# A change to a kernel

A Trainium2 kernel in raw Bass. Each change is traced through the code before it is run; then its result is given, and at the end why.

## The inputs

From the reference program:

~~~python
D_MODEL = 1024
BATCH = 1
SEQ = 256
DEPTH = 2
HEAD_DIM = 64
GROUP_W = D_MODEL // 4
MIX_W = 4 * GROUP_W
DIFF_HEADS = GROUP_W // HEAD_DIM
DIFF_QK_DIM = HEAD_DIM // 2
CONV_W = GROUP_W
CONV_KERNEL = 31
GMLP_HEADS = GROUP_W // HEAD_DIM
GMLP_W = GROUP_W
CHUNK = 128
FOX_HEADS = GROUP_W // HEAD_DIM
FOX_W = GROUP_W
D_FF = ((8 * D_MODEL // 3 + 127) // 128) * 128
Q_BLOCK = 128
N_MOD = 9
EPS = 1e-6
NEG_INF = -1e30
DIFF_Q0 = 0
DIFF_K0 = DIFF_Q0 + DIFF_HEADS * 2 * DIFF_QK_DIM
DIFF_V0 = DIFF_K0 + DIFF_HEADS * 2 * DIFF_QK_DIM
CONV0 = DIFF_V0 + DIFF_HEADS * HEAD_DIM
GMLP0 = CONV0 + 2 * CONV_W
FOX_Q0 = GMLP0 + 2 * GMLP_W
FOX_K0 = FOX_Q0 + FOX_W
FOX_V0 = FOX_K0 + FOX_W
FOX_F0 = FOX_V0 + FOX_W
IN_COLS = FOX_F0 + FOX_HEADS
HG_HEADS = 4
HG_DK = 128
HG_DV = 128
HG_WIDTH = HG_HEADS * HG_DK
HG_CHUNK = 64
AT_HEADS = 8
AT_KV_HEADS = 2
AT_HEAD_DIM = 64
AT_WIDTH = AT_HEADS * AT_HEAD_DIM
AT_KV_WIDTH = AT_KV_HEADS * AT_HEAD_DIM
WINDOW = 128
ATT_BLOCK = 128
def setup_inputs(seed=0):
    out = dict(first_inputs(seed))
    for name, value in second_inputs(seed + 1).items():
        if name != "x":
            out[name + "_2"] = value
    return out
def setup_inputs(seed=0):
    import zlib
    import numpy as np
    out = dict(_drawn_inputs(seed))
    spreads = {}
    factors = {'diff_qk_g': 5.321,
     'diff_out_g': 3.071,
     'conv_b': 4.621,
     'conv_norm_g': 3.65,
     'conv_norm_b': 8.0,
     'gmlp_norm_g': 7.01,
     'gmlp_norm_b': 8.0,
     'fox_qk_g': 8.0}
    for name, (base, spread) in spreads.items():
        noise = np.random.default_rng([zlib.crc32(name.encode()), seed]).standard_normal(out[name].shape)
        drawn = base * np.exp(spread * noise) if base else spread * noise
        out[name] = __import__('jax').numpy.asarray(drawn.astype(out[name].dtype))
    for name, factor in factors.items():
        out[name] = (out[name] * factor).astype(out[name].dtype)
    return out
~~~

## The kernel

This version passes the check below. Parts that the changes do not touch are left out, as marked.

~~~python
from contextlib import ExitStack
import concourse.bass as bass
from concourse import mybir
ALU = mybir.AluOpType
ACT = mybir.ActivationFunctionType
AX = mybir.AxisListType
F32 = mybir.dt.float32
F32R = mybir.dt.float32r
BF16 = mybir.dt.bfloat16
I32 = mybir.dt.int32
U8 = mybir.dt.uint8
P = 128
EPS = 1e-6
NEG = -1e30
GELU_A = 0.044715
GELU_B = -2.0 * 0.7978845608028654
LAM_INIT = (0.8 - 0.6, 0.8 - 0.6 * 0.7408182206817179)
MAGIC = 1597463007.0
PARTS = ("ffn", "mix", "ffn")
SUBS = 12
# ... lines 21 to 23 left out
        self.eng, self.sem, self.k = eng, sem, 0
# ... lines 25 to 28 left out
def program(nc, x, c, ada_w, ada_b, norm_g, ffn1_w_in, ffn1_w_out, ffn2_w_in, ffn2_w_out, w_in, w_out,
# ... lines 30 to 33 left out
    LAYERS, D, NADA = ada_w.shape
    S = x.shape[1]
    KC = D // P
    DFF = ffn1_w_out.shape[1]
    GROUPS = DFF // 256
    UNIT = 2048
# ... lines 40 to 45 left out
    with ExitStack() as ctx:
# ... lines 47 to 49 left out
        raw = sb("raw", [P, 3, UNIT])
        whi = sb("whi", [P, 3, UNIT], F32R)
        wlo = sb("wlo", [P, 3, UNIT], F32R)
# ... lines 53 to 60 left out
        gate = sb("gate", [P, 2, D])
        ssq = sb("ssq", [P, 4])
        psq = sb("psq", [P, 4])
        rstat = sb("rstat", [P, 2, 4])
        pstat = sb("pstat", [P, 2, 4])
        ident = sb("ident", [P, P])
# ... lines 67 to 72 left out
        ones_row = sb("ones_row", [P, P])
        zerow = sb("zerow", [P, P], BF16)
        amask = sb("amask", [P, 384])
        hmask = sb("hmask", [P, 8, P], U8)
        epsc = sb("epsc", [P, 1])
        prm = sb("prm", [P, 256])
        condT = sb("condT", [P, 3, KC])
        foxg = sb("foxg", [P, 4])
        diffg = sb("diffg", [P, 4])
        dog = sb("dog", [P, 2])
        fb = sb("fb", [4, 2])
        sinkb = sb("sinkb", [P, 16])
        lamb = sb("lamb", [P, 12])
        lbt = sb("lbt", [P, 6, 4])
        la = sb("la", [P, 2, 4])
        l1 = sb("l1", [P, 2, 4])
# ... lines 89 to 96 left out
        ARENA = 14912
        arena = sb("arena", [P, ARENA])
# ... lines 99 to 101 left out
        nrm = side[:, 2560:3328].rearrange("p (a b) -> p a b", a=3)
# ... lines 103 to 125 left out
        acc = c1(3072)
# ... lines 127 to 131 left out
        sel = c1(4, P)
        c1.at = ARENA - 1024
        wsT = c1(8, P)
        adaf = arena[:, 3072:9216].rearrange("p (a b) -> p a b", a=3)
        accg = arena[:, 9216:10240]
        adag = arena[:, 5120:6144]
        T0 = 3072 + 2048 + 5632
# ... lines 139 to 146 stand in the diff
        HC = c2(4, S)
        HV = c2(2, 512)
        AQ = c2(4, S)
        AK = c2(S)
        AV = c2(2, P)
        GA = c2(16, S)
        AT = c2(12, P)
        wmask = c2(384)
        dist = c2(384)
        iot2 = arena[:, 0:384].bitcast(I32)
# ... lines 157 to 161 left out
        ps = ctx.enter_context(nc.psum_tensor("ps", [P, 8, 512], F32))
        ACC, PVB, XT, HT, MB = 2, 5, 6, 6, 7
        def sem(name):
            return ctx.enter_context(nc.semaphore(name))
        raw_loaded = [sem(f"raw_loaded{i}") for i in range(3)]
        hi_done, lo_done, unit_used = sem("hi_done"), sem("lo_done"), sem("unit_used")
        x_loaded, c_loaded, out_stored = sem("x_loaded"), sem("c_loaded"), sem("out_stored")
        stage_loaded, smalls_loaded = sem("stage_loaded"), sem("smalls_loaded")
        ada0_loaded = [sem(f"ada0_loaded{i}") for i in range(3)]
        ada0_used = sem("ada0_used")
        adag_loaded, adag_used = sem("adag_loaded"), sem("adag_used")
        adam_loaded = [sem(f"adam_loaded{i}") for i in range(2)]
        adam_used = sem("adam_used")
        acc_zeroed, acc_init, accg_init = sem("acc_zeroed"), sem("acc_init"), sem("accg_init")
        mod_summed, mod_read = sem("mod_summed"), sem("mod_read")
# ... lines 177 to 184 stand in the diff
        acc_done, h_ready, sq_ready, ysq_ready = sem("acc_done"), sem("h_ready"), sem("sq_ready"), sem("ysq_ready")
        xs_ready, xt_done, xh_ready, x_ready = sem("xs_ready"), sem("xt_done"), sem("xh_ready"), sem("x_ready")
        rest_done, minus_ready = sem("rest_done"), sem("minus_ready")
        gu_ready, sig_ready = sem("gu_ready"), sem("sig_ready")
        prod_ready, h32_ready = sem("prod_ready"), sem("h32_ready")
        ht_done, hidh_ready, hid_ready = sem("ht_done"), sem("hidh_ready"), sem("hid_ready")
        tail_turned, tail_hidh, tail_hid = sem("tail_turned"), sem("tail_hidh"), sem("tail_hid")
        diag_ready, diag_used = sem("diag_ready"), sem("diag_used")
        ms_ready, y_ready = sem("ms_ready"), sem("y_ready")
        z_copied = [sem("z_copied0"), sem("z_copied1")]
# ... lines 195 to 217 left out
        class Layer:
# ... lines 219 to 222 left out
            def unit(self, k, i=0):
                return self.u0 + k + 3 * i
# ... lines 225 to 228 left out
            def ffn(self, j):
# ... lines 230 to 256 left out
        stage_rows = [
# ... lines 258 to 263 left out
        STAGES, STAGE_ROWS = len(stage_rows), (22, 124)
        CB, CG, CN, HLB, HGN, CW = 0, 4, 8, 12, 20, P
        def everywhere(a, n=P):
            return a.partition_broadcast(n)
        smalls = [(foxg[64 * r:64 * r + 64, :], fox_qk_g.rearrange("l t d -> d (l t)")) for r in range(2)]
# ... lines 269 to 278 left out
        SMALLS = len(smalls)
# ... lines 280 to 290 left out
        def _(sp):
            with nc.allow_non_contiguous_dma(reason="a thousand elements, one a partition"):
                sp.dma_start(condT[:, 0, :], c.rearrange("b (m p) -> p (b m)", p=P)).then_inc(c_loaded, 16)
            ada0 = ada_w[0].rearrange("(c p) n -> c p n", p=P)
            for k in range(KC):
                if k >= 3:
                    sp.wait_ge(ada0_used, k - 2)
                sp.dma_start(adaf[:, k % 3], ada0[k, :, 0:2048]).then_inc(ada0_loaded[k % 3], 16)
            def load(L, k, pieces, i=0):
                sp.wait_ge(lo_done, L.unit(k, i) + 1)
                sp.sem_inc(sp_waited, 1)
                for dst, src in pieces:
# ... lines 303 to 308 stand in the diff
                    n, l = L.sub(j), L.l
                    m = n + 1 if n < 5 else 0
                    if kind == "ffn":
# ... lines 312 to 322 left out
                        def tile_of(two, odd, t):
                            q = 3 * odd + t
                            sp.wait_ge(adam_used, 24 * (m - 1) + 6 * two + (q + 1))
                            sp.sem_inc(sp_waited, 1)
                            src = ada_chunks[bass.ds(2 * two + ((m // 3) * KC + odd), 1), :,
                                             3072 * (m % 3) + 1024 * t:3072 * (m % 3) + 1024 * t + 1024]
                            sp.dma_start(adam[:, q % 2, :], src.rearrange("c p n -> p (c n)")
                                         ).then_inc(adam_loaded[q % 2], 16)
# ... lines 331 to 336 stand in the diff
                            if tiles:
                                tile_of(two, odd, 1)
                            load(L, k0 + 4, whole(as2, k0 + 4, rows2(wd, l, i, GROUPS)), i)
                            if tiles:
                                tile_of(two, odd, 2)
                            if n == 0 and two is not None:
                                sp.wait_ge(adag_used, 2 * two + (odd + 1))
                                sp.sem_inc(sp_waited, 1)
                                src = ada_chunks[bass.ds(2 * two + odd, 1), :, 2048:3072]
                                sp.dma_start(adag, src.rearrange("c p n -> p (c n)")).then_inc(adag_loaded, 16)
# ... lines 347 to 432 left out
        SUMS = (0, 4) + tuple(4 + 6 * i for i in range(1, 6))
        @block.tensor
        def _(pe):
# ... lines 436 to 442 left out
                return pe.matmul(o, ah, wh, start=False, stop=stop, **kw)
            def split_ready(L, k, i=0):
# ... lines 445 to 465 stand in the diff
                pe.wait_ge(mod_read, SUMS[m] + q)
                pe.matmul(ps[:, sumb(m), :], ones_row[:, :], acc[:, 512 * q:512 * q + 512], start=True,
                          stop=True).then_inc(mod_summed, 1)
            def gate0(q):
                if q == 0:
                    pe.wait_ge(adag_used, KC + 1)
                    pe.wait_ge(mod_read, SUMS[1] + 6)
# ... lines 473 to 485 left out
            def rest_x(n, a, f):
                pe.wait_ge(xh_ready, 4 * n + 2 * a + f + 1)
                pe.matmul(ps[:, XT + f, :], minus[:, :], xh[:, 4 * f:4 * f + 4, a * P:a * P + P], start=False, stop=True,
                          skip_group_check=True).then_inc(rest_done, 1)
            def ffn(L, n, j, k0):
# ... lines 491 to 524 left out
                def down(k, a, fs=(0, 1), last=False):
                    wh, wl = as2(whi, k % 3), as2(wlo, k % 3)
                    t = slice(a * P, a * P + P)
                    for f in fs:
# ... lines 529 to 531 left out
                        for b in range(2):
                            ins = tok3(ps[:, ACC + 2 * a + b, :], ah, al,
# ... lines 534 to 540 stand in the diff
                rest_x(n, 0, 0)
                gate_up_first(k0, 0, 0, 0)
                turn_x(n, 0, 1)
                gate_up_first(k0, 0, 0, 1)
                rest_x(n, 0, 1)
                split_ready(L, k0 + 1)
# ... lines 547 to 562 stand in the diff
                    ki = 0 if isinstance(i, int) else i
                    between = sums or (lambda q: None)
# ... lines 565 to 605 left out
            def scores(L, st, q, k, base, width, gates=False):
                out_of = [lambda h: sc0[:, h, :], lambda h: sc1[:, h, :]]
                if gates:
                    for b in range(3):
                        ins = pe.matmul(ps[:, 2 + b, :], zerow[:, :], zerow[:, 0:1].to_broadcast([P, 512]), start=True, stop=True,
                                        skip_group_check=True)
                    st(ins)
                last = None
                for r0 in sorted({base(h)[0] for h in range(4)}):
                    if last is not None:
                        st(last)
                    for h in range(4):
# ... lines 618 to 620 left out
                        for qb in range(2):
                            last = pe.matmul(out_of[qb](h), q[r0:r0 + width, ch, qb * P:qb * P + P],
                                             k(r0, width, ch)[:, 0:P * (qb + 1)], start=not gates, stop=True,
                                             skip_group_check=gates)
                if gates:
                    st(last)
                    for h in range(4):
                        for qb in range(2):
# ... lines 629 to 631 left out
                            last = pe.matmul(o, sel[0:4, h, 0:P], gcum[0:4, 1, 0:keys], start=False, stop=True,
                                             skip_group_check=True)
# ... lines 634 to 914 left out
            for L in layers():
                for kind, j, k0 in parts(L.b):
                    (ffn if kind == "ffn" else mix1 if L.b else mix0)(L, L.sub(j), j, k0)
# ... lines 918 to 937 stand in the diff
                if L.b == 0 and unit_form(L, k) == "F":
                    act.activation(as8(whi, k % 3)[:, :, 0:4], as8(raw, k % 3)[:, :, 0:4],
                                   ACT.Copy).then_inc(hi_done, 1)
                else:
                    act.activation(whi[:, k % 3, :], raw[:, k % 3, :], ACT.Copy).then_inc(hi_done, 1)
            def used(L, k, i=0):
                act.wait_ge(unit_used, L.unit(k, i) + 4)
            def square(n, a, f):
                act.wait_ge(h_ready, 4 * (n - 1) + 2 * a + f + 1)
                act.activation(junk[:, f, :], h[:, a, 512 * f:512 * f + 512], ACT.Square, scale=1.0 / 32,
                               accum_out=ssq[:, 2 * a + f:2 * a + f + 1]).then_inc(sq_ready, 1)
# ... lines 949 to 957 left out
            def upper_x(n, a, f):
                act.wait_ge(xt_done, 4 * n + 2 * a + f + 1)
                act.activation(xh[:, 4 * f:4 * f + 4, a * P:a * P + P],
                               ps[:, XT + f, :].rearrange("p (c t) -> p c t", c=4), ACT.Copy).then_inc(xh_ready, 1)
            def lower_x(n, a, f):
                act.wait_ge(rest_done, 4 * n + 2 * a + f + 1)
                act.activation(xl[:, 4 * f:4 * f + 4, a * P:a * P + P],
                               ps[:, XT + f, :].rearrange("p (c t) -> p c t", c=4), ACT.Copy).then_inc(x_ready, 1)
            def boundary(n, L, k0):
                post = n - 1 if n > 6 else None
                scale = 1.0 / 32 if (n - 1) % 3 == 1 else 1.0 / 16
                if post is not None:
                    post_square(post, 0, 0, scale)
                    post_square(post, 0, 1, scale)
                if n == SUBS:
                    post_square(post, 1, 0, scale)
                    post_square(post, 1, 1, scale)
                    return
                square(n, 0, 0)
                square(n, 0, 1)
# ... lines 978 to 1001 stand in the diff
                for a in range(2):
                    for f in range(2):
                        if a:
                            act.wait_ge(sq_ready, f + 1)
                        act.activation(junk[:, f, :], h[:, a, 512 * f:512 * f + 512], ACT.Square, scale=1.0 / 32,
                                       accum_out=ssq[:, 2 * a + f:2 * a + f + 1]).then_inc(sq_ready, 1)
# ... lines 1008 to 1020 stand in the diff
                    act.activation(shift[:, 512 * q:512 * q + 512], ps[:, sumb(m), :], ACT.Copy).then_inc(mod_read, 1)
                else:
                    act.activation(gate[:, m % 2, 512 * (q - 4):512 * (q - 4) + 512], ps[:, sumb(m), :], ACT.Copy,
                                   scale=1.0 if m % 3 == 1 else 0.5).then_inc(mod_read, 1)
            def gate0(q):
                act.wait_ge(gate0_summed, q + 1)
                act.activation(gate[:, 0, 512 * q:512 * q + 512], ps[:, MB, :], ACT.Copy,
                               scale=0.5).then_inc(gate0_read, 1)
            def ffn(L, n, j, k0):
                g0, h0, m = L.ffn(j) * GROUPS, L.ffn(j) * (GROUPS - 1), (n + 1 if n < 5 else 0)
                def sigmoid(g, a, k=0, i=0):
                    if a:
                        act.wait_ge(unit_used, L.unit(k, i) + 4)
# ... lines 1034 to 1036 left out
                def upper(g):
                    act.wait_ge(ht_done, h0 + g + 1)
                    act.activation(hidh[:, :, :].rearrange("p f t -> p (f t)"), ps[:, HT, :],
                                   ACT.Copy).then_inc(hidh_ready, 1)
                def upper_last(a):
                    act.wait_ge(tail_turned, 2 * L.ffn(j) + a + 1)
# ... lines 1043 to 1049 stand in the diff
                with act.Fori(0, GROUPS - 3) as i:
                    hi(L, k0 + 4, i)
                    upper(i)
# ... lines 1053 to 1061 left out
                    summed(m, 1)
                upper(g)
                hi(L, k + 5)
# ... lines 1065 to 1070 stand in the diff
                hi(L, k + 7)
                if n == 0:
                    gate0(0)
# ... lines 1074 to 1084 stand in the diff
                st(act.activation(y, ms, ACT.Ln, bias=epsc[:, 0:1]))
                act.activation(y, y, ACT.Exp, scale=-0.5).then_inc(y_ready, 1)
            def copied(L, i):
# ... lines 1088 to 1105 left out
            def mix1(L, n, j, k0):
# ... lines 1107 to 1111 left out
                def decay(n):
# ... lines 1113 to 1115 left out
                    act.activation(e[:, :, 0:b], e[:, :, 0:b], ACT.Exp, scale=-1.0)
                    up = HC[:, :, P:S] if n == 8 else e[:, :, b:2 * b]
                    act.activation(e[:, :, b:2 * b], up, ACT.Exp).then_inc(s["le"], 1)
                def mixed(half):
                    act.wait_ge(s["branch"], 2 * l + half + 1)
                    c = 4 - 4 * half
                    for p in range(2):
                        act.activation(xo(c + 2 * p, c + 2 * p + 2), u8h[half][:, 512 * p:512 * p + 512],
# ... lines 1124 to 1130 stand in the diff
                hi(L, k0 + 4)
                copy(2)
                hi(L, k0 + 5)
# ... lines 1134 to 1136 left out
                st(act.activation(u8h[0], u8h[0], ACT.Exp, scale=-1.0))
                act.activation(u8h[0], u8h[0], ACT.Ln, bias=ones_col[:, 0:1]).then_inc(s["hz4"], 1)
# ... lines 1139 to 1220 left out
            def mix0(L, n, j, k0):
                l, m = L.l, n + 1
                def copy(i, func=ACT.Copy):
# ... lines 1224 to 1230 stand in the diff
                hi(L, k0 + 4)
                copy(2)
                copied(L, zi["gv"])
# ... lines 1234 to 1314 left out
        def _(dve):
            tt, ts, stt = dve.tensor_tensor, dve.tensor_scalar, dve.scalar_tensor_tensor
            st = Steps(dve, dve_step)
            dve.drain().then_inc(lo_done, 3)
            dve.memset(ones_d[:, :], 1.0 / D)
            dve.memset(ones_128[:, :], 1.0 / P)
            dve.memset(ones_col[:, :], 1.0)
# ... lines 1322 to 1327 stand in the diff
            st(dve.memset(blk32[:, :], 0.0))
            for g in range(4):
                dve.memset(blk32[32 * g:32 * g + 32, 32 * g:32 * g + 32], 1.0 / 32)
            dve.memset(la[:, 0, :], NEG)
            st(dve.memset(l1[:, 0, :], 0.0))
            def root(w, low, high, eps):
                m, y, t = w[:, 0:1], w[:, 1:2], w[:, 2:3]
                st(stt(m, low, eps, high, ALU.add, ALU.add))
                ts(y.bitcast(I32), m.bitcast(I32), -0.5, MAGIC, ALU.mult, ALU.add)
                st(ts(w[:, 3:4], m, -0.5, None, ALU.mult))
                for _ in range(3):
                    st(stt(t, y, y, w[:, 3:4], ALU.mult, ALU.mult))
                    st(stt(y, t, 1.5, y, ALU.add, ALU.mult))
# ... lines 1341 to 1408 stand in the diff
                    a = [as8(t, k % 3)[:, :, 0:4] for t in (wlo, raw, whi)]
                else:
                    a = [t[:, k % 3, :] for t in (wlo, raw, whi)]
                tt(a[0], a[1], a[2].bitcast(F32), ALU.subtract).then_inc(lo_done, 1)
            def used(L, k, i=0):
                dve.wait_ge(unit_used, L.unit(k, i) + 4)
# ... lines 1415 to 1451 left out
            def gained(n, a, f):
                c = slice(512 * f, 512 * f + 512)
                return tt(xs[:, a, c], h[:, a, c], gain[:, c], ALU.mult)
# ... lines 1455 to 1465 left out
            def boundary(n, L, k0):
                finish(n - 1, 0)
                if n == SUBS:
                    finish(n - 1, 1)
                    return
                if n < 6:
                    dve.wait_ge(mod_read, SUMS[n] + 6)
                    gained(n, 0, 0)
                else:
                    dve.wait_ge(gate_loaded, 16 * (n - 5))
# ... lines 1476 to 1482 stand in the diff
                norm_root(n, 1)
# ... lines 1484 to 1512 stand in the diff
                stt(seg, adam[:, at, :], scalar, seg, ALU.mult, ALU.add).then_inc(adam_used, 1)
            def ada_gate(k):
                dve.wait_ge(adag_loaded, 16 * k + 16)
                dve.wait_ge(accg_init, 16)
                dve.wait_ge(adag_used, k + 1)
                stt(accg, adag, condT[:, 2, bass.ds(k, 1)], accg, ALU.mult, ALU.add).then_inc(adag_used, 1)
            def ffn(L, n, j, k0):
                g0, h0, m = L.ffn(j) * GROUPS, L.ffn(j) * (GROUPS - 1), (n + 1 if n < 5 else 0)
# ... lines 1521 to 1554 left out
                if m:
                    with dve.Fori(0, KC // 2) as two:
                        group(2 * two, two, 0)
                        group(2 * two + 1, two, 1)
# ... lines 1559 to 1561 left out
                g = GROUPS - 3
                k = k0 + 3 * g
# ... lines 1564 to 1569 stand in the diff
                product(g + 1, 1)
# ... lines 1571 to 1585 stand in the diff
                dve.wait_ge(z_copied[L.b], L.l * NZ[L.b] + i + 1)
            def logits(L, st, a, tile, mask, scale, g=None):
                dve.wait_ge(s["scores"], seq(L, ROUNDS, a + 1))
                stt(tile[:, :, 0:P], sc0, scale, mask[:, 0:P].unsqueeze(1).to_broadcast([P, 4, P]), ALU.mult, ALU.add)
                stt(tile[:, :, P:3 * P], sc1, scale, mask[:, P:3 * P].unsqueeze(1).to_broadcast([P, 4, 2 * P]),
                    ALU.mult, ALU.add).then_inc(s["scores_read"], 1)
# ... lines 1592 to 1908 left out
            for L in layers():
                for kind, j, k0 in parts(L.b):
# ... lines 1911 to 1913 left out
                    (ffn if kind == "ffn" else mix1 if L.b else mix0)(L, n, j, k0)
            boundary(SUBS, None, 0)
        @block.gpsimd
        def _(pool):
            st = Steps(pool, pool_step)
# ... lines 1919 to 1928 stand in the diff
            st(pool.affine_select(out=ident[:, :], in_=ident[:, :], compare_op=ALU.not_equal, fill=1.0, base=0,
                                  pattern=[[-1, P]], channel_multiplier=1))
            st(pool.memset(amask[:, :], 0.0))
# ... lines 1932 to 1942 stand in the diff
                st(pool.memset(acc[:, :], 0.0))
                pool.dma_start(acc[0:1, :], ada_b[m // 3:m // 3 + 1, 3072 * (m % 3):3072 * (m % 3) + 3072]
                               ).then_inc(acc_init, 16)
            def next_gain(n):
# ... lines 1947 to 1949 left out
                src = norm_gains_2[l, 2 * j:2 * j + 1] if b else norm_g[l, j:j + 1]
# ... lines 1951 to 1956 left out
            def diagonals(l):
                for d in range(TAPS):
# ... lines 1959 to 1962 left out
                    pool.tensor_scalar(diag[d % RING], ident[:, :], w, 0.0, ALU.mult, ALU.add).then_inc(diag_ready, 1)
            def late_consts():
                st(pool.memset(wmask[:, :], 0.0))
                for at in (0, 2 * P):
                    st(pool.affine_select(out=wmask[:, at:at + P], in_=wmask[:, at:at + P], compare_op=ALU.is_ge,
                                          fill=NEG, base=0, pattern=[[-1, P]], channel_multiplier=1))
                st(pool.affine_select(out=wmask[:, P:2 * P], in_=wmask[:, P:2 * P], compare_op=ALU.is_gt, fill=NEG,
# ... lines 1970 to 1976 stand in the diff
                    start_sums(n)
                next_gain(n)
# ... lines 1979 to 1982 left out
_INS = ["x", "c", "ada_w", "ada_b", "norm_g", "ffn1_w_in", "ffn1_w_out", "ffn2_w_in", "ffn2_w_out", "w_in", "w_out",
# ... lines 1984 to 2003 left out
~~~

## The check

Each version is built for the chip and then run in the instruction-level simulator with its race detector on. The run must end, and the outputs must be finite and agree with the reference within bounds. A version can fail by a data race, a semaphore race, a deadlock, NaN or inf, wrong values, a read of memory that it has not written, or a refusal by the build. The simulator fills memory that was never written with NaN and refuses most reads of bytes that still belong to an earlier tile.

## Change 1, to the kernel above

~~~diff
--- before.py
+++ after.py
@@ -139,8 +139,8 @@
         wsn = arena[:, T0:T0 + 1024].rearrange("p (a b) -> p a b", a=8)
         lraw = arena[:, T0 + 1024:T0 + 1280].rearrange("p (a b) -> p a b", a=8)
         lprod = arena[:, T0 + 1280:T0 + 1408].rearrange("p (a b) -> p a b", a=4)
-        iot = arena[:, T0 + 1408:T0 + 1664].bitcast(I32)
-        dis0 = arena[:, T0 + 1664:T0 + 1792]
+        tri = nrm[:, 0, 0:P]
+        bias0 = gate[:, :, :].rearrange("p a d -> p (a d)")
         stage = arena[:, T0 + 1792:T0 + 2048].rearrange("p (a b) -> p a b", a=2)
         c2 = Carve()
         HQ, HG, HF, HK = c2(4, S), c2(4, S), c2(4, S), c2(4, S)
@@ -177,8 +177,8 @@
         gate0_summed, gate0_read = sem("gate0_summed"), sem("gate0_read")
         gain_loaded, gate_loaded = sem("gain_loaded"), sem("gate_loaded")
         consts_ready, consts2_ready, dconsts_ready = sem("consts_ready"), sem("consts2_ready"), sem("dconsts_ready")
-        stage_turned, prm_ready, cond_ready = sem("stage_turned"), sem("prm_ready"), sem("cond_ready")
-        ws_turned = sem("ws_turned")
+        ones_ready, bias_loaded = sem("ones_ready"), sem("bias_loaded")
+        setup_turned, setup_kept = sem("setup_turned"), sem("setup_kept")
         dve_step, pe_step, act_step, pool_step = sem("dve_step"), sem("pe_step"), sem("act_step"), sem("pool_step")
         sp_waited, pool_waited, dve_waited = sem("sp_waited"), sem("pool_waited"), sem("dve_waited")
         act_setup = sem("act_setup")
@@ -303,6 +303,12 @@
                     sp.dma_start(dst, src).then_inc(raw_loaded[k % 3], LOADED // len(pieces))
             def whole(form, k, src):
                 return [(form(raw, k % 3), src)]
+            def setup_loads():
+                for dst, src in stage_rows:
+                    sp.dma_start(dst, src).then_inc(stage_loaded, 16)
+                with nc.allow_non_contiguous_dma(reason="a few hundred parameters, an element a partition"):
+                    for dst, src in smalls:
+                        sp.dma_start(dst, src).then_inc(smalls_loaded, 16)
             ada_chunks = ada_w.rearrange("l (c p) n -> (l c) p n", p=P)
             for L in layers():
                 for kind, j, k0 in parts(L.b):
@@ -331,6 +337,8 @@
                         def group(i, two=None, odd=0):
                             tiles = m and two is not None
                             gu(k0 + 2, 0, i * 256 + 256, i)
+                            if n == 0 and two is None and i == 0:
+                                setup_loads()
                             if tiles:
                                 tile_of(two, odd, 0)
                             gu(k0 + 3, 1, i * 256 + 256, i)
@@ -445,21 +453,22 @@
                 pe.wait_ge(lo_done, L.unit(k, i) + 4)
             st = Steps(pe, pe_step)
             pe.drain().then_inc(unit_used, 3)
-            pe.wait_ge(consts_ready, 1)
-            pe.wait_ge(stage_loaded, STAGES * 16)
-            for t, n in enumerate(STAGE_ROWS):
-                ins = pe.transpose(ps[:, 7, t * P:t * P + n], stage[0:n, t, :], ident[0:n, 0:n])
-            ins.then_inc(stage_turned, 1)
-            pe.wait_ge(smalls_loaded, SMALLS * 16)
-            for i in range(8):
-                ins = pe.transpose(ps[:, 4 + i // 4, (i % 4) * P:(i % 4) * P + P], wsn[:, i, :], ident[:, :])
-                if i % 4 == 3:
-                    ins.then_inc(ws_turned, 1)
-            pe.wait_ge(dconsts_ready, 1)
-            pe.wait_ge(ada0_used, KC)
+            pe.wait_ge(ones_ready, 1)
+            pe.wait_ge(bias_loaded, 16)
             for q in range(4):
-                pe.matmul(ps[:, q, :], ones_row[:, :], acc[:, 512 * q:512 * q + 512], start=True,
+                pe.matmul(ps[:, q, :], ones_row[0:1, :], bias0[0:1, 512 * q:512 * q + 512], start=True, stop=False)
+            for i, q in enumerate((2, 3, 0, 1)):
+                pe.wait_ge(ada0_used, KC + i)
+                pe.matmul(ps[:, q, :], ones_row[:, :], acc[:, 512 * q:512 * q + 512], start=False,
                           stop=True).then_inc(mod_summed, 1)
+            def turn_setup():
+                pe.wait_ge(stage_loaded, STAGES * 16)
+                pe.wait_ge(smalls_loaded, SMALLS * 16)
+                for t, n in enumerate(STAGE_ROWS):
+                    pe.transpose(ps[:, 3, t * P:t * P + n], stage[0:n, t, :], ident[0:n, 0:n])
+                for i in range(8):
+                    ins = pe.transpose(ps[:, 4 + i // 4, (i % 4) * P:(i % 4) * P + P], wsn[:, i, :], ident[:, :])
+                ins.then_inc(setup_turned, 1)
             def modulation(m, q):
                 if q == 0:
                     pe.wait_ge(adam_used, 24 * m + 2)
@@ -534,7 +543,12 @@
                                        wh[:, f, 512 * b:512 * b + 512], wl[:, f, 512 * b:512 * b + 512],
                                        skip_group_check=True)
                     return ins
+                def zero_sums():
+                    for b in range(4):
+                        pe.matmul(ps[:, ACC + b, :], zerow[:, :], zerow[:, 0:1].to_broadcast([P, 512]), start=True,
+                                  stop=True, skip_group_check=True)
                 if n == 0:
+                    pe.wait_ge(consts_ready, 1)
                     pe.wait_ge(minus_ready, 1)
                 turn_x(n, 0, 0)
                 split_ready(L, k0)
@@ -547,16 +561,20 @@
                 gate_up_first(k0 + 1, 0, 1, 0)
                 gate_up_first(k0 + 1, 0, 1, 1).then_inc(gu_ready, 1)
                 turn_x(n, 1, 0)
-                for b in range(4):
-                    pe.matmul(ps[:, ACC + b, :], zerow[:, :], zerow[:, 0:1].to_broadcast([P, 512]), start=True, stop=True,
-                              skip_group_check=True)
+                if n:
+                    zero_sums()
                 rest_x(n, 1, 0)
                 gate_up_first(k0, 1, 0, 0)
                 turn_x(n, 1, 1)
                 gate_up_first(k0, 1, 0, 1).then_inc(unit_used, 1)
                 rest_x(n, 1, 1)
+                if n == 0:
+                    turn_setup()
                 gate_up_first(k0 + 1, 1, 1, 0)
                 gate_up_first(k0 + 1, 1, 1, 1).then_inc(unit_used, 1)
+                if n == 0:
+                    pe.wait_ge(setup_kept, 1)
+                    zero_sums()
                 def group(i, k, g, sums=None, last=False):
                     if not isinstance(i, int):
                         k, g = k0, i
@@ -918,20 +936,23 @@
         @block.scalar
         def _(act):
             act.dma_start(h[:, :, :], x.rearrange("b (a p) d -> p (b a) d", p=P)).then_inc(x_loaded, 16)
-            for dst, src in stage_rows:
-                act.dma_start(dst, src).then_inc(stage_loaded, 16)
-            with nc.allow_non_contiguous_dma(reason="a few hundred parameters, an element a partition"):
-                for dst, src in smalls:
-                    act.dma_start(dst, src).then_inc(smalls_loaded, 16)
+            act.dma_start(bias0[0:1, :], ada_b[0:1, 0:2048]).then_inc(bias_loaded, 16)
             st = Steps(act, act_step)
             act.wait_ge(c_loaded, 16)
             act.activation(condT[:, 1, :], condT[:, 0, :], ACT.Sigmoid).then_inc(act_setup, 1)
-            act.wait_ge(s["lam"], 1)
-            act.activation(lamb[:, 4:8], lamb[:, 0:4], ACT.Exp).then_inc(act_setup, 1)
-            act.wait_ge(s["lam"], 2)
-            act.activation(lbt[:, 2:4, :], lbt[:, 0:2, :], ACT.Exp).then_inc(act_setup, 1)
-            act.wait_ge(s["lam"], 3)
-            act.activation(lbt[:, 5, :], lbt[:, 4, :], ACT.Ln).then_inc(act_setup, 1)
+            def setup_kept_out():
+                act.wait_ge(setup_turned, 1)
+                for t, n in enumerate(STAGE_ROWS):
+                    act.activation(prm[:, t * P:t * P + n], ps[:, 3, t * P:t * P + n], ACT.Copy)
+                act.activation(wsT[:, :, :].rearrange("p h t -> p (h t)"),
+                               ps[:, 4:6, :].rearrange("p b n -> p (b n)"), ACT.Copy).then_inc(setup_kept, 1)
+            def setup_exps():
+                act.wait_ge(s["lam"], 1)
+                act.activation(lamb[:, 4:8], lamb[:, 0:4], ACT.Exp)
+                act.activation(lbt[:, 2:4, :], lbt[:, 0:2, :], ACT.Exp).then_inc(act_setup, 1)
+            def setup_log():
+                act.wait_ge(s["lam"], 2)
+                act.activation(lbt[:, 5, :], lbt[:, 4, :], ACT.Ln).then_inc(act_setup, 1)
             def hi(L, k, i=0):
                 act.wait_ge(raw_loaded[k % 3], LOADED * L.turn(k, i) + LOADED)
                 act.wait_ge(unit_used, L.unit(k, i) + 1)
@@ -978,24 +999,35 @@
                 if post is not None:
                     post_square(post, 1, 0, scale)
                     post_square(post, 1, 1, scale)
-                hi(L, k0 + 1)
+                if PARTS[(n - 1) % 3] != "ffn":
+                    hi(L, k0 + 1)
                 upper_x(n, 0, 0)
-                if PARTS[n % 3] == "ffn":
+                if PARTS[n % 3] == "mix":
+                    upper_x(n, 0, 1)
+                    lower_x(n, 0, 0)
+                    lower_x(n, 0, 1)
+                    square(n, 1, 0)
+                    square(n, 1, 1)
+                elif post is None:
+                    lower_x(n, 0, 0)
+                    square(n, 1, 0)
+                    upper_x(n, 0, 1)
+                    square(n, 1, 1)
+                    lower_x(n, 0, 1)
+                else:
                     lower_x(n, 0, 0)
                     upper_x(n, 0, 1)
+                    square(n, 1, 0)
+                    lower_x(n, 0, 1)
+                    square(n, 1, 1)
+                hi(L, k0 + 2)
+                upper_x(n, 1, 0)
+                if PARTS[n % 3] == "mix":
+                    upper_x(n, 1, 1)
+                    lower_x(n, 1, 0)
                 else:
-                    upper_x(n, 0, 1)
-                    lower_x(n, 0, 0)
-                lower_x(n, 0, 1)
-                square(n, 1, 0)
-                square(n, 1, 1)
-                upper_x(n, 1, 0)
-                if PARTS[n % 3] == "ffn":
                     lower_x(n, 1, 0)
                     upper_x(n, 1, 1)
-                else:
-                    upper_x(n, 1, 1)
-                    lower_x(n, 1, 0)
                 lower_x(n, 1, 1)
             def first():
                 act.wait_ge(x_loaded, 16)
@@ -1008,13 +1040,17 @@
                 L = layers()[0]
                 hi(L, 0)
                 for q in range(2):
-                    act.wait_ge(mod_summed, q + 1)
+                    act.wait_ge(mod_summed, q + 3)
                     act.activation(shift[:, 512 * q:512 * q + 512], ps[:, q, :], ACT.Copy).then_inc(mod_read, 1)
+                upper_x(0, 0, 0)
                 hi(L, 1)
-                for a in range(2):
-                    for f in range(2):
-                        upper_x(0, a, f)
-                        lower_x(0, a, f)
+                lower_x(0, 0, 0)
+                upper_x(0, 0, 1)
+                lower_x(0, 0, 1)
+                for f in range(2):
+                    upper_x(0, 1, f)
+                    lower_x(0, 1, f)
+                setup_kept_out()
             def summed(m, q):
                 act.wait_ge(mod_summed, SUMS[m] + q + 1)
                 if q < 2:
@@ -1043,7 +1079,8 @@
                     act.activation(lasth[:, 2 * a:2 * a + 2, :],
                                    ps[:, HT + a, 0:S].rearrange("p (c t) -> p c t", c=2),
                                    ACT.Copy).then_inc(tail_hidh, 1)
-                hi(L, k0 + 2)
+                if n == 0:
+                    hi(L, k0 + 2)
                 sigmoid(0, 0)
                 sigmoid(0, 1, k0 + 1)
                 hi(L, k0 + 3)
@@ -1065,6 +1102,8 @@
                 sigmoid(g + 1, 0)
                 sigmoid(g + 1, 1, k + 3)
                 hi(L, k + 6)
+                if n == 0:
+                    setup_exps()
                 if m:
                     summed(m, 4)
                     summed(m, 5)
@@ -1074,11 +1113,15 @@
                     gate0(1)
                 upper(g + 1)
                 hi(L, k + 8)
+                if n == 0:
+                    setup_log()
                 sigmoid(g + 2, 0)
+                if n < SUBS - 1:
+                    hi(L, k + 9)
                 sigmoid(g + 2, 1, k + 6)
                 upper_last(0)
                 if n < SUBS - 1:
-                    hi(L, k + 9)
+                    hi(L, k + 10)
                 upper_last(1)
             def rs(st, e, y, ms):
                 act.wait_ge(ms_ready, e + 1)
@@ -1124,7 +1167,6 @@
                                        ACT.Copy).then_inc(s["mixh"], 1)
                 if n == 7:
                     act.wait_ge(consts2_ready, 1)
-                hi(L, k0 + 2)
                 copy(0)
                 hi(L, k0 + 3)
                 copy(1)
@@ -1224,7 +1266,6 @@
                     used(L, k0 + i)
                     w = S if ZU1[i][2] == "F" else 2 * S
                     act.activation(Z[:, i, 0:w], ps[:, i % 2, 0:w], func).then_inc(z_copied[0], 1)
-                hi(L, k0 + 2)
                 copy(0)
                 hi(L, k0 + 3)
                 copy(1)
@@ -1322,6 +1363,7 @@
             dve.memset(ones_row[:, :], 1.0)
             dve.memset(epsc[:, :], EPS)
             dve.memset(zerow[:, :], 0.0)
+            dve.drain().then_inc(ones_ready, 1)
             st(dve.memset(blk64[:, :], 0.0))
             for g in range(2):
                 dve.memset(blk64[64 * g:64 * g + 64, 64 * g:64 * g + 64], 1.0 / 64)
@@ -1341,68 +1383,74 @@
                 return y
             dve.wait_ge(consts_ready, 1)
             ts(minus[:, :], ident[:, :], -1.0, None, ALU.mult).then_inc(minus_ready, 1)
-            tri, gt = nrm[:, 0, 0:P], nrm[:, 1, 0:P]
-            st(ts(tri, dis0, 0.0, None, ALU.is_le))
-            st(ts(gt, dis0, 0.0, None, ALU.is_lt))
-            xi, xf, ge = nrm[:, 2, 0:P].bitcast(I32), nrm[:, 2, P:2 * P], nrm[:, 1, P:2 * P]
-            st(tt(xi, iot[:, 0:P], iot[:, P:2 * P], ALU.bitwise_xor))
-            st(dve.tensor_copy(xf, xi))
-            ts(hmask[:, 0, :], xf, 0.0, None, ALU.is_equal)
-            st(tt(xf, xf, gt, ALU.mult))
-            for n in range(1, 8):
-                b = 1 << (n - 1)
-                st(ts(ge, xf, float(b), None, ALU.is_ge))
-                st(stt(hmask[:, n, :], xf, float(2 * b), ge, ALU.is_lt, ALU.mult))
-            dve.wait_ge(stage_turned, 1)
-            for t, n in enumerate(STAGE_ROWS):
-                ins = dve.tensor_copy(prm[:, t * P:t * P + n], ps[:, 7, t * P:t * P + n])
-            ins.then_inc(prm_ready, 1)
             def ada_first(ks):
                 for k in ks:
                     dve.wait_ge(ada0_loaded[k % 3], 16 * (k // 3 + 1))
-                    if k:
-                        dve.wait_ge(ada0_used, k)
-                    else:
-                        dve.wait_ge(acc_init, 16)
-                    stt(acc[:, 0:2048], adaf[:, k % 3], condT[:, 2, k:k + 1], acc[:, 0:2048], ALU.mult,
-                        ALU.add).then_inc(ada0_used, 1)
+                    if not k:
+                        ts(acc[:, 0:2048], adaf[:, 0], condT[:, 2, 0:1], None, ALU.mult).then_inc(ada0_used, 1)
+                        continue
+                    dve.wait_ge(ada0_used, k)
+                    for c in [slice(0, 2048)] if k < KC - 1 else [slice(512 * q, 512 * q + 512) for q in (2, 3, 0, 1)]:
+                        stt(acc[:, c], adaf[:, k % 3, c], condT[:, 2, k:k + 1], acc[:, c], ALU.mult,
+                            ALU.add).then_inc(ada0_used, 1)
+            def first_root(a):
+                dve.wait_ge(sq_ready, 2 * a + 2)
+                root(rstat[:, a, :], ssq[:, 2 * a:2 * a + 1], ssq[:, 2 * a + 1:2 * a + 2], EPS)
             dve.wait_ge(act_setup, 1)
             st(tt(condT[:, 2, :], condT[:, 1, :], condT[:, 0, :], ALU.mult))
-            ada_first(range(3))
-            for b in range(2):
-                dve.wait_ge(ws_turned, b + 1)
-                tt(wsT[:, 4 * b:4 * b + 4, :], ps[:, 4 + b, :].rearrange("p (h t) -> p h t", h=4),
-                   tri.unsqueeze(1).to_broadcast([P, 4, P]), ALU.mult)
-            ada_first(range(3, 4))
-            dve.wait_ge(smalls_loaded, SMALLS * 16)
-            lv = lraw[:, :, :].rearrange("p (a b) d -> p a b d", b=2)
-            st(tt(lprod[:, :, :], lv[:, :, 0, :], lv[:, :, 1, :], ALU.mult))
-            dve.tensor_reduce(lamb[:, 0:4], lprod[:, :, :], AX.X, ALU.add).then_inc(s["lam"], 1)
-            dve.wait_ge(act_setup, 2)
-            for l in range(LAYERS):
-                st(tt(lamb[:, 8 + l:9 + l], lamb[:, 4 + 2 * l:5 + 2 * l], lamb[:, 5 + 2 * l:6 + 2 * l], ALU.subtract))
-                st(ts(lamb[:, 8 + l:9 + l], lamb[:, 8 + l:9 + l], LAM_INIT[l], None, ALU.add))
-                st(ts(dog[:, l:l + 1], dog[:, l:l + 1], 1.0 - LAM_INIT[l], None, ALU.mult))
-                st(ts(foxg[:, 2 * l:2 * l + 1], foxg[:, 2 * l:2 * l + 1], 0.125, None, ALU.mult))
-            b0, b1 = prm[:, HLB:HLB + 4], prm[:, HLB + 4:HLB + 8]
-            st(tt(lbt[:, 4, :], b0, b1, ALU.max))
-            st(tt(lbt[:, 0, :], b0, lbt[:, 4, :], ALU.subtract))
-            tt(lbt[:, 1, :], b1, lbt[:, 4, :], ALU.subtract).then_inc(s["lam"], 1)
-            dve.wait_ge(act_setup, 3)
-            tt(lbt[:, 4, :], lbt[:, 2, :], lbt[:, 3, :], ALU.add).then_inc(s["lam"], 1)
-            dve.wait_ge(act_setup, 4)
-            tt(la[:, 1, :], lbt[:, 1, :], lbt[:, 5, :], ALU.subtract)
-            tt(l1[:, 1, :], lbt[:, 0, :], lbt[:, 5, :], ALU.subtract).then_inc(dconsts_ready, 1)
-            dve.wait_ge(dconsts_ready, 1)
-            for a in range(2):
-                dve.wait_ge(sq_ready, 2 * a + 2)
-                root(rstat[:, a, :], ssq[:, 2 * a:2 * a + 1], ssq[:, 2 * a + 1:2 * a + 2], EPS)
-            tt(sel[0:4, :, :], ident[0:4, 0:4].unsqueeze(2).to_broadcast([4, 4, P]),
-               ident[0:4, 0:4].unsqueeze(2).to_broadcast([4, 4, P]), ALU.mult)
-            ada_first(range(4, KC))
-            dve.wait_ge(ada0_used, KC)
+            ada_first(range(1))
+            first_root(0)
+            ada_first(range(1, KC))
+            dve.wait_ge(ada0_used, KC + 3)
             dve.drain().then_inc(adam_used, 2)
             dve.drain().then_inc(adag_used, 1)
+            first_root(1)
+            def setup_sums():
+                dve.wait_ge(smalls_loaded, SMALLS * 16)
+                dve.wait_ge(setup_kept, 1)
+                lv = lraw[:, :, :].rearrange("p (a b) d -> p a b d", b=2)
+                b0, b1 = prm[:, HLB:HLB + 4], prm[:, HLB + 4:HLB + 8]
+                tt(lprod[:, :, :], lv[:, :, 0, :], lv[:, :, 1, :], ALU.mult)
+                st(tt(lbt[:, 4, :], b0, b1, ALU.max))
+                dve.tensor_reduce(lamb[:, 0:4], lprod[:, :, :], AX.X, ALU.add)
+                tt(lbt[:, 0, :], b0, lbt[:, 4, :], ALU.subtract)
+                tt(lbt[:, 1, :], b1, lbt[:, 4, :], ALU.subtract).then_inc(s["lam"], 1)
+                tt(wsT[:, :, :], wsT[:, :, :], tri.unsqueeze(1).to_broadcast([P, 8, P]), ALU.mult)
+                for l in range(LAYERS):
+                    ts(dog[:, l:l + 1], dog[:, l:l + 1], 1.0 - LAM_INIT[l], None, ALU.mult)
+                    ts(foxg[:, 2 * l:2 * l + 1], foxg[:, 2 * l:2 * l + 1], 0.125, None, ALU.mult)
+                tt(sel[0:4, :, :], ident[0:4, 0:4].unsqueeze(2).to_broadcast([4, 4, P]),
+                   ident[0:4, 0:4].unsqueeze(2).to_broadcast([4, 4, P]), ALU.mult)
+            def setup_bounds():
+                dve.wait_ge(act_setup, 2)
+                tt(lbt[:, 4, :], lbt[:, 2, :], lbt[:, 3, :], ALU.add).then_inc(s["lam"], 1)
+                for l in range(LAYERS):
+                    st(tt(lamb[:, 8 + l:9 + l], lamb[:, 4 + 2 * l:5 + 2 * l], lamb[:, 5 + 2 * l:6 + 2 * l], ALU.subtract))
+                    st(ts(lamb[:, 8 + l:9 + l], lamb[:, 8 + l:9 + l], LAM_INIT[l], None, ALU.add))
+            def setup_logs():
+                dve.wait_ge(act_setup, 3)
+                tt(la[:, 1, :], lbt[:, 1, :], lbt[:, 5, :], ALU.subtract)
+                tt(l1[:, 1, :], lbt[:, 0, :], lbt[:, 5, :], ALU.subtract).then_inc(dconsts_ready, 1)
+            def level_masks(part):
+                gt, xi = nrm[:, 1, 0:P], nrm[:, 2, 0:P].bitcast(I32)
+                xf, ge = nrm[:, 2, P:2 * P], nrm[:, 1, P:2 * P]
+                if part == 0:
+                    dve.wait_ge(consts2_ready, 1)
+                    ts(gt, dist[:, 0:P], 0.0, None, ALU.is_lt)
+                    st(tt(xi, iot2[:, 0:P], iot2[:, P:2 * P], ALU.bitwise_xor))
+                    st(dve.tensor_copy(xf, xi))
+                    st(ts(hmask[:, 0, :], xf, 0.0, None, ALU.is_equal))
+                    st(tt(xf, xf, gt, ALU.mult))
+                for n in ((1,), (2, 3, 4), (5, 6, 7))[part]:
+                    b = 1 << (n - 1)
+                    st(ts(ge, xf, float(b), None, ALU.is_ge))
+                    st(stt(hmask[:, n, :], xf, float(2 * b), ge, ALU.is_lt, ALU.mult))
+            def lo_part(L, k, part):
+                c = slice(1024 * part, 1024 * part + 1024)
+                dve.wait_ge(hi_done, L.unit(k) + 1)
+                ins = tt(wlo[:, k % 3, c], raw[:, k % 3, c], whi[:, k % 3, c].bitcast(F32), ALU.subtract)
+                if part:
+                    ins.then_inc(lo_done, 1)
             def lo(L, k, i=0):
                 dve.wait_ge(hi_done, L.unit(k, i) + 1)
                 if L.b == 0 and unit_form(L, k) == "F":
@@ -1476,7 +1524,10 @@
                 norm_root(n, 0)
                 scale_x(n, 0, 0)
                 scale_x(n, 0, 1)
-                lo(L, k0 + 1)
+                if PARTS[(n - 1) % 3] != "ffn":
+                    lo(L, k0 + 1)
+                elif n < 7:
+                    lo_part(L, k0 + 1, 1)
                 finish(n - 1, 1)
                 if n < 6:
                     gained(n, 1, 0)
@@ -1484,29 +1535,29 @@
                 scale_x(n, 1, 0)
                 scale_x(n, 1, 1)
             def summed(m, q):
-                dve.wait_ge(mod_summed, SUMS[m] + q + 1)
+                dve.wait_ge(mod_summed, SUMS[m] + q + 1 if m else q - 1)
                 if q == 2:
                     dve.wait_ge(gain_loaded, 16 * (m + 1))
                 c = slice(512 * (q - 2), 512 * (q - 2) + 512)
                 stt(gain[:, c], ps[:, sumb(m) if m else q, :], 1.0, gain[:, c], ALU.add, ALU.mult).then_inc(mod_read, 1)
             def first():
                 L = layers()[0]
-                lo(L, 0)
                 summed(0, 2)
                 summed(0, 3)
                 dve.wait_ge(mod_read, 4)
                 st(gained(0, 0, 0))
                 scale_x(0, 0, 0)
+                lo(L, 0)
                 scale_x(0, 0, 1)
+                lo(L, 1)
                 st(gained(0, 1, 0))
                 scale_x(0, 1, 0)
                 scale_x(0, 1, 1)
-                lo(L, 1)
             def ada(m, q, two=0):
                 at, k = q % 2, 2 * two + q // 3
                 dve.wait_ge(adam_loaded[at], (16 * (12 * (m - 1) + q // 2 + 1)) + 48 * two)
                 if q == 0:
-                    dve.wait_ge(acc_init, 16 * (m + 1))
+                    dve.wait_ge(acc_init, 16 * m)
                 dve.wait_ge(adam_used, 24 * (m - 1) + 6 * two + (q + 2))
                 seg = acc[:, 1024 * (q % 3):1024 * (q % 3) + 1024]
                 scalar = condT[:, 2, bass.ds(k, 1)]
@@ -1564,6 +1615,8 @@
                 lo(L, k + 4)
                 lower(g)
                 lo(L, k + 5)
+                if n == 6:
+                    level_masks(0)
                 product(g + 1, 0)
                 if m:
                     summed(m, 2)
@@ -1571,15 +1624,29 @@
                 if m:
                     summed(m, 3)
                 lo(L, k + 6)
+                if n == 0:
+                    setup_sums()
+                if n == 6:
+                    level_masks(1)
                 lo(L, k + 7)
                 lower(g + 1)
+                if n == 0:
+                    setup_bounds()
+                if n == 6:
+                    level_masks(2)
                 lo(L, k + 8)
+                if n == 0:
+                    setup_logs()
                 product(g + 2, 0)
                 product(g + 2, 1)
                 lower_last(0)
                 if n < SUBS - 1:
                     lo(L, k + 9)
                 lower_last(1)
+                if n < SUBS - 1:
+                    lo_part(L, k + 10, 0)
+                    if n > 5:
+                        lo_part(L, k + 10, 1)
                 if n == 0:
                     dve.wait_ge(gate0_read, 2)
             def copied(L, i):
@@ -1919,10 +1986,6 @@
             def until(sem_, value):
                 pool.wait_ge(sem_, value)
                 pool.sem_inc(pool_waited, 1)
-            st(pool.memset(acc[:, :], 0.0))
-            st(pool.memset(accg, 0.0))
-            pool.dma_start(acc[0:1, 0:2048], ada_b[0:1, 0:2048]).then_inc(acc_init, 16)
-            pool.dma_start(accg[0:1, :], ada_b[0:1, 2048:3072]).then_inc(accg_init, 16)
             pool.dma_start(gain[:, :], norm_g[0, 0:1].rearrange("o d -> (o d)").partition_broadcast(P)
                            ).then_inc(gain_loaded, 16)
             st(pool.memset(ident[:, :], 0.0))
@@ -1932,11 +1995,12 @@
             for at in (0, 2 * P):
                 st(pool.affine_select(out=amask[:, at:at + P], in_=amask[:, at:at + P], compare_op=ALU.is_ge,
                                       fill=NEG, base=0, pattern=[[-1, P]], channel_multiplier=1))
-            st(pool.iota(iot[:, 0:P], pattern=[[-1, P]], base=0, channel_multiplier=1))
-            st(pool.tensor_copy(dis0, iot[:, 0:P]))
-            st(pool.iota(iot[:, 0:P], pattern=[[0, P]], base=0, channel_multiplier=1))
-            st(pool.iota(iot[:, P:2 * P], pattern=[[1, P]], base=0, channel_multiplier=0))
+            st(pool.memset(tri, 1.0))
+            st(pool.affine_select(out=tri, in_=tri, compare_op=ALU.is_ge, fill=0.0, base=0, pattern=[[1, P]],
+                                  channel_multiplier=-1))
             pool.drain().then_inc(consts_ready, 1)
+            st(pool.memset(accg, 0.0))
+            pool.dma_start(accg[0:1, :], ada_b[0:1, 2048:3072]).then_inc(accg_init, 16)
             def start_sums(n):
                 m = n + 1
                 pool.wait_ge(mod_summed, SUMS[m])
@@ -1970,7 +2034,9 @@
                                       base=0, pattern=[[1, P]], channel_multiplier=-1))
                 st(pool.iota(iot2[:, 0:P], pattern=[[-1, P]], base=0, channel_multiplier=1))
                 st(pool.iota(iot2[:, P:3 * P], pattern=[[-1, 2 * P]], base=P, channel_multiplier=1))
-                pool.tensor_copy(dist[:, :], iot2[:, 0:3 * P])
+                st(pool.tensor_copy(dist[:, :], iot2[:, 0:3 * P]))
+                st(pool.iota(iot2[:, 0:P], pattern=[[0, P]], base=0, channel_multiplier=1))
+                st(pool.iota(iot2[:, P:2 * P], pattern=[[1, P]], base=0, channel_multiplier=0))
                 pool.drain().then_inc(consts2_ready, 1)
             for n in range(SUBS - 1):
                 if n < 5:
~~~

### Trace

1. The diff, in order.
- Views: `iot` and `dis0` go. `tri` becomes `nrm[:, 0, 0:P]`, and `bias0` is `gate` flattened to 2048 columns.
- Semaphores: `stage_turned`, `prm_ready`, `cond_ready` and `ws_turned` go. `ones_ready`, `bias_loaded`, `setup_turned` and `setup_kept` come.
- SP: the stage and small loads move behind unit `k0 + 2` of sub-layer 0.
- PE: bias matmuls into banks 0 to 3, sums in order 2, 3, 0, 1, `turn_setup` into banks 3 to 5, and a later `zero_sums` at n = 0.
- ACT: bias load, setup copies, exps and log moved, the boundary reordered, `hi` of `k0 + 1` and `k0 + 2` moved.
- DVE: `ada_first`, `first_root`, `setup_*`, `level_masks`, `lo_part`, and new constants in `summed` and `ada`.
- Pool: no first `acc` memset or load, `tri` built there, `accg` later, two iotas in `late_consts`.

2. Does the `ada0_used` count hold? KC = 8. k = 0 writes all of `acc[:, 0:2048]` by `ts`, giving 1, so no unwritten byte is read. k = 1 waits 1 and gives 2; k = 4 gives 5; k = 6 gives 7. k = 7 waits 7 and issues column blocks 2, 3, 0, 1, giving 8, 9, 10, 11. PE waits `KC + i`, which is 8 to 11, in the same block order. SP waits `k - 2`, at most 5. The DVE drain waits `KC + 3` = 11. All agree.

3. Is the bias summed right? The K = 1 matmuls read row 0 of `ones_row` (`ones_ready`) and `bias0` (`bias_loaded` 16). They use `start=True, stop=False`, and the 128-row matmul follows with `start=False`. The Trainium skill (PSUM) says the first clears the bank's bits and sets those of the columns written, and a later unflagged matmul adds. One group is open per bank, so each sum is bias plus acc. Does `gate` lose `bias0` too early? ACT first writes `gate` after later values of `mod_summed`, which PE raises after the bias matmuls.

4. Who reads which sum? `mod_summed` is 1 for bank 2, 2 for bank 3, 3 for bank 0, 4 for bank 1. DVE waits `q - 1`: 1 for q = 2, 2 for q = 3. The conditional takes the whole sum as its first arm, so m > 0 keeps its old value. ACT waits `q + 3`: 3 and 4. `mod_read` still reaches 4. No bank is read while PE writes it.

5. `acc_init`: the first increment now comes from `start_sums(0)`, behind `mod_summed` 4. `ada` waits `16 * m`, so m = 1 waits 16 and m = 5 waits 80. `accg_init` still reaches 16, and its memset precedes the DMA through `st`.

6. Can the start lock up? DVE scales block (0, 0) after `mod_read` 4, PE turns it, ACT runs `upper_x(0, 0, 0)`, then `hi(L, 1)`, then `lower_x`. DVE `lo(L, 0)` needs only `hi(L, 0)`, issued before. `lo(L, 1)` needs `hi(L, 1)`, which waits on nothing later than `xt_done` 1. `first_root(1)` waits `sq_ready` 4, given by ACT before any of this. It flows.

7. Do the setup loads reach PE? `load` waits `lo_done` at unit + 1; unit 2 waits 3, which the drain gives, so `lo_done` does not hold SP before `setup_loads`. The call needs `two is None and i == 0`; the lines calling the SP `group` are left out, so this cannot be confirmed.

8. Are banks 3 to 5 free for `turn_setup`? DVE read bank 3 before `mod_read` 4, hence before the `xs_ready` that PE waited for. Banks 4 and 5 hold nothing yet. ACT copies all three and raises `setup_kept`; PE waits for that before `zero_sums` clears banks 2 to 5. ACT gets there after `lower_x(0, 1, 1)`, whose `rest_x(n, 1, 1)` PE issues before `turn_setup`. No cycle, no collision.

9. Setup chain in the tail. DVE `setup_sums` (after `lo(k + 6)`) gives `lam` 1. ACT `setup_exps` (after `hi(k + 6)`) gives `act_setup` 2. DVE `setup_bounds` gives `lam` 2 after `lower(g + 1)`; ACT has run `upper(g + 1)` before `setup_log`, which gives 3. `setup_logs` then finishes before `product(g + 2, 0)`. `lprod` is read by the reduce after an `st` on the next instruction, and `lbt[:, 4]` likewise. The later mixer follows the last products, which replaces the dropped `dconsts_ready` wait for PE.

10. Is `tri` the same mask? The select keeps 1 where j - p >= 0; the old test was p - j <= 0. Equal. It must survive ffn 0 in `side`; other users of `side` are left out.

11. Moved splits. `hi(k + 9)` waits `unit_used` at unit(k + 9) + 1 = unit(k + 6) + 4, the very value `sigmoid(g + 2, 1, k + 6)` waits for, so the swap adds no dependence on PE. `hi(k + 10)` needs k + 7 used and loaded behind `lo(k + 7)`. `hi(k0 + 2)` now sits in every boundary and is kept in `ffn` only at n = 0: one split per unit.

12. `lo_done` count for `k0 + 1`. After ffn n = 0, 2, 3, 5, part 0 comes in the tail and part 1 in boundary n + 1, at most 6, which passes `n < 7`. After n = 6, 8, 9 both parts come in the tail and the boundary does none. After a mixer the whole `lo` remains. One increment each. ACT issues `hi(k + 10)` before `upper_last(1)`, which DVE's `lower_last(1)` needs, but what `hi(k + 10)` waits for, k + 7 used and its own load, does not need `lower_last(1)`, so no cycle.

13. Boundary order on ACT: `square(n, 1, 0)` before `upper_x(n, 0, 1)` waits for DVE `finish(n - 1, 1)`. DVE reaches that after both scalings and `k0 + 1`'s split, none needing that upper copy. Closed.

14. `level_masks`: `dist` holds p - j, as `dis0` did; `iot2` then holds p and j, behind an `st` on the copy. `gt` and `ge` lie in separate halves of slot 1. Use begins at n = 7, and building ends in ffn 6. `xf` must last through three parts beside hidden `product` lines. Where pool calls `late_consts` is left out; ACT needed it only at n = 7.

15. Who waited for `prm_ready`? No printed line did. Pool's `diagonals` may read `prm`, now written by ACT later than before; its wait and its call site are left out. This could hide a race or a missing name, but nothing printed shows either.

16. Weighing: every printed count, bank and order closes. The riskiest new access is the setup transposes in accumulator banks 3 to 5, closed by `pe.wait_ge(setup_kept, 1)` before `zero_sums()`. What remains is unseen, among it `diagonals` against `prm` and the tenancy of `side`. The forecast is a pass.

Verdict before the run: it passes the check (chance of passing: 70 in 100).

### Result

The version passed the check.

## Why change 1 passed

A near version failed with a semaphore race:

~~~text
SemaphoreRace: Activation (I-9455) increments semaphore 124:mod_read from 2 to 3 and is not ordered after DVE (I-11422)'s wait for it >= 2, which can be met by DVE (I-11418) (incremented it to 1), DVE (I-11420) (incremented it to 2) and also by DVE (I-11418) (incremented it to 1) and this update: on hardware the wait may pass after either.
~~~

From that version to this one:

~~~diff
--- before.py
+++ after.py
@@ -1545,7 +1545,6 @@
                 summed(0, 2)
                 summed(0, 3)
-                dve.wait_ge(mod_read, 2)
+                dve.wait_ge(mod_read, 4)
                 st(gained(0, 0, 0))
-                dve.wait_ge(mod_read, 4)
                 scale_x(0, 0, 0)
                 lo(L, 0)
~~~

`mod_read` has two incrementing engines. For the first modulation (m = 0) DVE raises it twice, in `summed(0, 2)` and `summed(0, 3)`, and ACT raises it twice after copying banks 0 and 1 to `shift`. The change makes banks 2 and 3 ready first (`for i, q in enumerate((2, 3, 0, 1))`), so DVE can hold both gain halves before ACT has copied anything.

The near version used that with `dve.wait_ge(mod_read, 2)` before `st(gained(0, 0, 0))`, meant to cover DVE's own two increments. ACT's increments are ordered neither after that wait nor after DVE's two increments. The message says that 2 can be met by DVE I-11418 and I-11420, or by I-11418 and an ACT update. The printed ACT update, I-9455, is the one from 2 to 3. The checker's rule is that an increment which a wait did not count races with it when it is ordered neither after the wait nor after the increments that the wait counted, and the wait can also be met with it in place of one of those.

This version keeps `dve.wait_ge(mod_read, 4)` before `st(gained(0, 0, 0))`. Only four increments are due by then, two from each engine, so 4 can be met in one way only: both gain halves and both shift halves are done. The next `mod_read` increments belong to m = 1, whose sums come later. On a chip the near version was not run.

The trace in hindsight. The forecast was right. Steps 4 and 6 came nearest: they count `mod_read` to 4 and place the wait for 4 before block (0, 0). Neither says that two unordered engines raise it, so the trace did not see why a smaller value would race. Step 16 named the transposes in banks 3 to 5 as riskiest; the near run shows a closer danger.

Steps 7, 10 and 15 rested on left-out lines: the SP calls of `group`, the other users of `side`, and `diagonals` against `prm`. Step 8's claim that banks 4 and 5 hold nothing also leans on a left-out body. The pass settles these doubts for the simulator only.

To carry over. When a change makes some sums ready earlier on a semaphore raised by two engines, check that each wait names a total that only one set of increments can reach; a partial count meant for one engine's own increments can be met by the other's.
